# A change to a kernel

A Trainium2 kernel in Tile. Each change is traced through the code before it is run; then its result is given, and at the end why.

## The inputs

From the reference program:

~~~python
D_MODEL = 1024
BATCH = 1
SEQ = 256
DEPTH = 2
HEAD_DIM = 64
DSA_HEADS = 4
DSA_TOPK = 256
IDX_HEADS = 8
IDX_DIM = 32
FOX_HEADS = 6
NSA_HEADS = 6
NSA_KV_GROUPS = 2
NSA_HPG = NSA_HEADS // NSA_KV_GROUPS
NSA_CMP_LEN = 32
NSA_CMP_STRIDE = 16
NSA_SEL_BLOCK = 64
NSA_SEL_N = 16
NSA_WINDOW = 512
NSA_Q_BLOCK = 64
Q_BLOCK = 128
ROPE_THETA = 10000.0
LN_EPS = 1e-5
ALPHA = (2.0 * DEPTH) ** 0.25
BETA = (8.0 * DEPTH) ** -0.25
DSA_W = DSA_HEADS * HEAD_DIM
FOX_W = FOX_HEADS * HEAD_DIM
NSA_W = NSA_HEADS * HEAD_DIM
NSA_KV_W = NSA_KV_GROUPS * HEAD_DIM
MIX_W = DSA_W + FOX_W + NSA_W
IN_WIDTH = sum(w for _, w in IN_SPLITS)
kernel_name = "hybrid_dsa_fox_nsa_parallel_heads"
_drawn_inputs = setup_inputs
def setup_inputs(seed: int = 0) -> dict:
    key = jax.random.key(seed)
    ks = jax.random.split(key, 12)
    D = D_MODEL
    L = NSA_CMP_LEN
    nrm = lambda k, shape, s: jax.random.normal(k, shape, jnp.float32) * s
    return {
        "x": nrm(ks[0], (BATCH, SEQ, D), 1.0),
        "c": nrm(ks[1], (BATCH, D), 1.0),
        "w_ada": nrm(ks[2], (DEPTH, D, 3 * D), 0.1 * D ** -0.5),
        "b_ada": nrm(ks[3], (DEPTH, 3 * D), 0.01),
        "w_in": nrm(ks[4], (DEPTH, D, IN_WIDTH), D ** -0.5),
        "b_f": jax.random.uniform(ks[5], (DEPTH, FOX_HEADS), jnp.float32, 1.0, 4.0),
        "cmp_pe": nrm(ks[6], (DEPTH, 2, L, HEAD_DIM), 0.1),
        "cmp_w1": nrm(ks[7], (DEPTH, 2, L * HEAD_DIM, HEAD_DIM), (L * HEAD_DIM) ** -0.5),
        "cmp_w2": nrm(ks[8], (DEPTH, 2, HEAD_DIM, HEAD_DIM), HEAD_DIM ** -0.5),
        "w_out": nrm(ks[9], (DEPTH, MIX_W, D), BETA * MIX_W ** -0.5),
        "ln_g": 1.0 + nrm(ks[10], (DEPTH, D), 0.01),
        "ln_b": nrm(ks[11], (DEPTH, D), 0.01),
    }
def setup_inputs(seed=0):
    import zlib
    import numpy as np
    out = dict(_drawn_inputs(seed))
    spreads = {}
    factors = {'b_ada': 8.0, 'b_f': 2.689, 'cmp_pe': 8.0, 'ln_g': 4.035, 'ln_b': 3.914}
    for name, (base, spread) in spreads.items():
        noise = np.random.default_rng([zlib.crc32(name.encode()), seed]).standard_normal(out[name].shape)
        drawn = base * np.exp(spread * noise) if base else spread * noise
        out[name] = __import__('jax').numpy.asarray(drawn.astype(out[name].dtype))
    for name, factor in factors.items():
        out[name] = (out[name] * factor).astype(out[name].dtype)
    return out
~~~

## The kernel

This version passes the check below. Parts that the changes do not touch are left out, as marked.

~~~python
import math
from contextlib import ExitStack
import numpy as np
import concourse.bass as bass
import concourse.tile as tile
from concourse import mybir
from concourse._compat import with_exitstack
F32 = mybir.dt.float32
F32R = mybir.dt.float32r
BF16 = mybir.dt.bfloat16
ALU = mybir.AluOpType
AF = mybir.ActivationFunctionType
AX = mybir.AxisListType
PSUM = bass.MemoryType.PSUM
P = 128
S = 256
D = 1024
NK = D // P
DEPTH = 2
HD = 64
NC_CMP = 15
TOPK = 64
ALPHA = (2.0 * DEPTH) ** 0.25
EPS = 1e-5
NEG = -1.0e30
FILL = -3.0e38
TAKEN = -3.4e38
SPLITS = (
# ... lines 29 to 35 left out
COL = {}
# ... lines 37 to 40 left out
IN_WIDTH = _o
NSA_HEAD_ORDER = (0, 3, 1, 4, 2, 5)
NSA_PERM = np.concatenate([np.arange(h * HD, (h + 1) * HD) for h in NSA_HEAD_ORDER])
MIX_PERM = np.concatenate([np.arange(256), 640 + NSA_PERM, np.arange(256, 640)])
VCOLS = np.concatenate([COL[n] for n in ("dsa_v", "nsa_vs", "nsa_vw", "fox_v")])
CHUNKS = {
# ... lines 47 to 51 left out
TILES = [COL["nsa_kc"], COL["nsa_vc"]]
# ... lines 53 to 55 left out
GATE_TILES = [COL["gate"][MIX_PERM][i * P:(i + 1) * P] for i in range(8)]
FIRST = [("AB", "CD")] * 7 + [("AB", "C", "D")]
def stream_plan():
    plan, off = {}, 0
    def put(key, n):
        nonlocal off
        plan[key] = (off, n)
        off += n
# ... lines 64 to 82 left out
PLAN, TOT = stream_plan()
def build_stream(w_ada, w_in, w_out, cmp_w1, cmp_w2):
    out = np.empty((P, TOT), w_in.dtype)
    def put(key, a):
        off, n = PLAN[key]
        out[:, off:off + n] = a.reshape(P, n)
# ... lines 89 to 111 left out
def rope_tables(dim):
    half = dim // 2
    inv = (np.float32(10000.0) ** (-np.arange(half, dtype=np.float32) / np.float32(half))).astype(np.float32)
    ang = np.arange(S, dtype=np.float32)[:, None] * inv[None, :]
    c, s = np.cos(ang), np.sin(ang)
    cf = np.concatenate([c, c], 1).reshape(2, P, dim).transpose(1, 0, 2)
    sf = np.concatenate([-s, s], 1).reshape(2, P, dim).transpose(1, 0, 2)
    return np.ascontiguousarray(cf, np.float32), np.ascontiguousarray(sf, np.float32)
# ... lines 120 to 130 left out
    fill = np.where(causal < 0, FILL, 0.0).astype(np.float32)
# ... lines 132 to 150 left out
def bcast(ap, axis, n):
    return ap.unsqueeze(axis).to_broadcast([*ap.shape[:axis], n, *ap.shape[axis:]])
def stream_order():
    o = []
    def chunk(c, l):
        o.extend((c, l, q) for q in range(4))
    def ada(l, j):
        o.extend(("ada", l, j, h) for h in range(2))
    def adag(l, j):
        o.extend(("ada", l, 2 * j + i, 2) for i in range(2))
    def tiles(l, i):
        o.append(("T", l, i))
# ... lines 163 to 191 left out
        for _, keys in extra:
# ... lines 193 to 196 left out
class Order:
    LAT = dict(P=0.22, A=0.14, V=0.13, G=0.16)
    def __init__(self, caps):
        self.free_at = {e: 0.0 for e in "PAVG"}
        self.caps = dict(caps)
        self.slots = {k: [0.0] * n for k, n in caps.items()}
        self.ev = {}
        self.tasks = []
        self.seq = 0
        self.now = 0.0
        self.room = {}
        self.used = {}
    def spawn(self, gen, prio):
        self.seq += 1
        t = dict(gen=gen, prio=prio, seq=self.seq, ready=self.now, req=None)
        self.tasks.append(t)
        self._next(t)
    def _next(self, t):
        try:
            t["req"] = next(t["gen"])
        except StopIteration:
            self.tasks.remove(t)
    def set(self, *name):
        self.ev[name] = self.now
    def release(self, tag, n=1):
        cls = None
        if isinstance(tag, tuple):
            tag, cls = tag
            self.used[tag, cls] -= n
        self.slots[tag].extend([self.now] * n)
# ... lines 227 to 259 left out
    def _key(t):
        p = t["prio"]
        return (p() if callable(p) else p, t["seq"])
    def run(self):
        while True:
# ... lines 265 to 284 left out
            self._next(t)
def pr(name, l):
    return PR.get(f"{name}{l}", PR.get(name))
def fmm(*cols):
    return sum(max(c, 128) for c in cols) / 600.0
def rmm(cols, n=1):
    return n * cols / 2400.0
def cact(n, ptr=0):
    return 0.08 + 0.00087 * n + 0.093 * ptr
def cvec(n, k=1):
    return k * (0.08 + 0.00107 * n)
def cfast(n, k=1):
    return k * (0.08 + 0.00055 * n)
def cpool(n):
    return 0.1 + 0.0022 * n
RW = [6, 5]
PR = dict(zn='VV', upart=4, ul='VVVV', nrm='AAAA', cord='ABDC', t1q=0, cuts=(0, 512, 1024), oq=(0, 1, 2, 3), tord=(0, 1, 2, 3, 4, 5, 6, 7, 8, 9, 10, 11, 12, 13, 14, 15), gpp=(0, 1), res=-3.5, warm=10, tol=0.1, ada_at=(12, 0.25), adag_at=((0, 0.5), (11, 1)), ow=(512, 256), aff=0, tw=512, nact=((0, 0), (1, 0), (0, 1), (1, 1)), pro='', gp0=(0, 1), gp1=(0, 1), acc=4, s=2, pt=1, o=3, ms=3, side=8, topk=3, idx=2, dec=0.5, cmp=1.2, nsa=1.6, dsa=1.7, fox=1.8, gate=4, gate1=6, ada=6, main=10, ev=0, split=4, nahead=2, acc1=1.5, cmp1=3, dec0=1.45, nsa1=1.6, topk1=6, nsa0=1.3, dec1=0.5, idx1=0.3, tord1=(2, 3, 4, 5, 6, 7, 0, 1, 8, 9, 10, 11, 12, 13, 14, 15), dsa0=1.4, oq0=(1, 0, 2, 3), cmp0=1.2, fox1=1.5, dsa1=1.7, fox0=1.1, oq1=(1, 2, 3, 0), topk0=3, tord0=(0, 1, 2, 3, 4, 5, 6, 7, 8, 9, 10, 11, 12, 13, 14, 15), idx0=2, nrm1='AAAA', nrm0='AAAA', t1q0=0, t1q1=0)
@with_exitstack
def trunk(ctx: ExitStack, tc: tile.TileContext, xT, x, crow, wst, bcol, lncol, lnrow, bf_b, pe_b,
          cst, cstb, selm, out, offs):
    nc = tc.nc
    RAW, WH = RW
    V, A, T, G = nc.vector, nc.scalar, nc.tensor, nc.gpsimd
    con = ctx.enter_context(tc.tile_pool(name="con", bufs=1))
    wp = ctx.enter_context(tc.tile_pool(name="wp", bufs=1))
    act = ctx.enter_context(tc.tile_pool(name="act", bufs=1))
    sm = ctx.enter_context(tc.tile_pool(name="sm", bufs=1))
    pp = ctx.enter_context(tc.tile_pool(name="pp", bufs=1, space=PSUM))
    ctx.enter_context(tc.manual_schedule())
    SB = {"chunk": 3, "roped": 2, "osb": 6, "sg": 4, "p": 4, "pT": 4, "t2k": 3, "iacc": 2, "u": 2}
    CAP = {"abc": 8, "acc": PR["acc"], "s": PR["s"], "pt": PR["pt"], "o": PR["o"], "ms": PR["ms"], "ad": 1}
    od = Order({"b": 8, "wh": WH, **SB})
    uid = [0]
    def nm(s):
        uid[0] += 1
        return f"{s}_{uid[0]}"
    def bank(cls, n=1):
        return ("R", "b", n, cls, CAP[cls])
    def unbank(cls, n=1):
        od.release(("b", cls), n)
    def lock(tag, n=1):
        return ("R", tag, n, None, 0)
    def until(*names):
        return ("U", names)
    def ps(*shape):
        n = int(np.prod(shape))
        t = pp.tile([P, 512], F32, tag="b", name=nm("b"), bufs=8)
        v = t[:, :n]
        if len(shape) == 2:
            v = v.rearrange("p (a b) -> p a b", b=shape[1])
        elif len(shape) == 3:
            v = v.rearrange("p (a b c) -> p a b c", b=shape[1], c=shape[2])
        return v
    def buf(tag, *shape):
        return act.tile([P, *shape], F32, tag=tag, name=nm(tag), bufs=SB[tag])
    def small(shape, name, bufs=2, dt=F32, pool=None):
        return (pool or sm).tile(shape, dt, tag=name, name=nm(name), bufs=bufs)
    c_row = act.tile([P, D], F32, tag="row", name="c_row", bufs=1)
    c_sb = c_row[0:1, :]
    cbc = con.tile([P, D], F32, name="cbc")
    A.dma_start(cbc[:, 512:], crow[:, 512:].to_broadcast([P, 512]))
    nc.sync.dma_start(c_sb, crow)
    ones = act.tile([P, S], F32, tag="f1", name="ones", bufs=1)[0:1, 0:P]
    V.memset(ones, 1.0)
    hot = act.tile([P, 512], BF16, tag="f0", name="hot", bufs=1)
    V.memset(hot, 0.0)
    bcol_sb = con.tile([P, DEPTH, 8, 3], F32, name="bcol_sb")
    A.dma_start(bcol_sb, bcol)
    ident_f = con.tile([P, P], F32, name="ident_f")
    A.dma_start(ident_f, selm)
    cf = con.tile([P, cst.shape[1]], F32, name="cf")
    cb = con.tile([P, cstb.shape[1]], BF16, name="cb")
    xT_sb = act.tile([P, 8, S], F32, tag="mH", name="xT_sb")
    x_sb = act.tile([P, 2, D], F32, tag="x", name="x_sb")
    lncol_sb = con.tile([P, DEPTH, 2, 8], F32, name="lncol_sb")
    G.dma_start(lncol_sb, lncol)
    bf_sb = con.tile([P, DEPTH, 6], F32, name="bf_sb")
    G.dma_start(bf_sb, bf_b.to_broadcast([P, DEPTH, 6]))
    w2_sb = con.tile([P, DEPTH, HD], F32, name="w2_sb")
    pe_sb = con.tile([P, DEPTH, 2, 16], F32, name="pe_sb")
# ... lines 365 to 367 left out
    fixed = {("rope",): (cf[:, :nt], cst[:, :nt]), ("masks",): (cf[:, nt:], cst[:, nt:]), ("cb",): (cb, cstb),
             ("x",): (x_sb, x), ("pe",): (pe_sb, pe_b)}
    for l, (o, n) in enumerate(w2):
        fixed["w2", l] = (w2_sb[:, l, :], wst[:, o:o + n])
    for j in range(8):
        fixed["xt", j] = (xT_sb[:, j, :], xT[:, j, :])
    def cv(name):
        o, shp = offs[name]
        n = int(np.prod(shp))
        v = cf[:, o:o + n]
        if len(shp) == 2:
            v = v.rearrange("p (a b) -> p a b", b=shp[1])
        elif len(shp) == 3:
            v = v.rearrange("p (a b c) -> p a b c", b=shp[1], c=shp[2])
        return v
    cos64, sin64, cos32, sin32 = cv("c64"), cv("s64"), cv("c32"), cv("s32")
    tri, causal, fill, cmask = (cv(k) for k in ("tri", "causal", "fill", "cm"))
    ident = ident_f
    ident_b = cb[:, 0:P]
    diag_b = cb[:, P:2 * P]
    esel_b = cb[0:96, 2 * P:2 * P + 6 * P].rearrange("p (h q) -> p h q", q=P)
    mods = [con.tile([P, 8, 3], F32, name=f"mod{l}") for l in range(DEPTH)]
# ... lines 390 to 394 left out
    def load_more():
        while nload[0] < len(order):
            key = order[nload[0]]
            if key in fixed:
                nc.sync.dma_start(*fixed[key])
                dma[0] += 0.5
                nload[0] += 1
                od.ev["raw", key] = dma[0]
                continue
            if live[0] == RAW:
                return
            o, n = PLAN[key]
            t = wp.tile([P, 1024], F32, tag="raw", name=nm("raw"), bufs=RAW)
# ... lines 408 to 411 left out
            dma[0] = max(dma[0] + n * P * 4 / 0.355e6, issue + 2.2 + n * P * 4 / 0.355e6)
            od.ev["raw", key] = dma[0]
            nload[0] += 1
            live[0] += 1
    def raw_done(n=1):
        live[0] -= n
        slot_at.extend([od.now] * n)
        load_more()
# ... lines 420 to 422 left out
    def split_prio():
        return lambda: (-1 if nsplit[0] - consumed[0] < PR["nahead"] else PR["split"])
    def lo_prio(i):
        return lambda: (-1 if i - consumed[0] < PR["nahead"] else PR["split"])
    def split_hi():
        for key in splits:
            yield until(("raw", key))
            yield lock("wh")
            n = loaded[key].shape[1]
            yield ("A", cact(n))
            h = wp.tile([P, 1024], F32R, tag="wh", name=nm("wh"), bufs=WH)
            A.copy(h[:, :n], loaded[key])
# ... lines 435 to 440 left out
    def split_lo(key, on_pool):
        yield until(("wh", key))
        n = loaded[key].shape[1]
        yield ("G", cpool(n)) if on_pool else ("V", cvec(n) - 0.04)
        raw = loaded.pop(key)
        h = ready[key]
        lo = wp.tile([P, 1024], F32R, tag="wl", name=nm("wl"), bufs=WH)
# ... lines 448 to 455 left out
    def piece(key, n):
        return tuple(v.rearrange("p (k n) -> p k n", n=n) for v in ready[key])
    def piece_done(key):
        del ready[key]
        consumed[0] += 1
        od.release("wh")
    def mm3(o, ah, al, bh, bl, start, stop):
        T.matmul(o, ah, bh, start=start, stop=False)
        T.matmul(o, ah, bl, start=False, stop=False)
        T.matmul(o, al, bh, start=False, stop=stop)
    def spread_c():
        od.ev["crow"] = 2.4
        yield until("crow")
        yield bank("ad")
        yield ("P", 2 * fmm(512))
        pc = ps(512)
        T.matmul(pc, ones, c_sb[:, 0:512], start=True, stop=True)
        yield ("A", cact(512))
        A.copy(cbc[:, 0:512], pc)
        unbank("ad")
        od.set("c")
        yield bank("ad")
        yield ("P", PR["warm"] * 512 / 1200)
        pw = ps(512)
        for i in range(PR["warm"]):
            T.matmul(pw, hot[:, 0:P], hot, start=True, stop=True)
        unbank("ad")
    def ada_gemv(l, j, h):
        key = ("ada", l, j, h)
        yield until(("raw", key), ("c",))
        yield ("V", 1.14)
        w = loaded.pop(key)
        V.scalar_tensor_tensor(w, w, 1.0, cbc, op0=ALU.mult, op1=ALU.mult, accum_out=mods[l][:, j, h:h + 1])
        raw_done()
    def ada_first():
        for j in range(8):
            for h in range(2):
                yield from ada_gemv(0, j, h)
            if j == 0:
                yield ("V", 0.15)
                for i in (0, 2):
                    V.tensor_scalar(bcol_sb[:, :, :, i], bcol_sb[:, :, :, i], 1.0, None, op0=ALU.add)
            yield ("V", 0.1)
            m = mods[0][:, j, 0:2]
            V.tensor_tensor(m, m, bcol_sb[:, 0, j, 0:2], op=ALU.add)
            od.set("mod", 0, j)
    def ada_second():
        for j in range(8):
            for h in range(2):
                yield from ada_gemv(1, j, h)
        yield ("V", 0.6)
        m, ln = mods[1], lncol_sb[:, 0]
        V.tensor_tensor(m[:, :, 0:2], m[:, :, 0:2], bcol_sb[:, 1, :, 0:2], op=ALU.add)
        tmp = small([P, 8], "modt", 1)
        V.tensor_tensor(tmp, ln[:, 1, :], m[:, :, 0], op=ALU.mult)
        V.tensor_tensor(m[:, :, 1], m[:, :, 1], tmp, op=ALU.add)
        V.tensor_tensor(m[:, :, 0], m[:, :, 0], ln[:, 0, :], op=ALU.mult)
        od.set("fold")
    Gr = {}
    def gate_task(l):
# ... lines 516 to 518 left out
        m = mods[l][:, :, 2]
        V.tensor_tensor(m, m, bcol_sb[:, l, :, 2], op=ALU.add)
        Gr[l] = small([P, D], "row", 1, pool=act)
        for n in range(2):
            yield bank("ad")
            yield ("P", 4 * fmm(128))
            rows = ps(4, P)
            for i in range(4):
                T.matmul(rows[:, i, :], mods[l][:, 4 * n + i, 2:3].to_broadcast([P, P]), ident_f, start=True,
                         stop=True)
            yield ("A", cact(512))
            A.copy(Gr[l][:, 512 * n:512 * n + 512], rows.rearrange("p a b -> p (a b)"))
            unbank("ad")
            od.set("grow", l, n)
    def rope(dst, src, nh, dim, t, E=None):
        E = E or V
        cosf, sinf = (cos64, sin64) if dim == 64 else (cos32, sin32)
        hf = dim // 2
        x3 = src.rearrange("p (h d) -> p h d", d=dim)
        d3 = dst.rearrange("p (h d) -> p h d", d=dim)
        tmp = small([P, 384], "ropeg" if E is G else "ropet", 1)
        t3 = tmp[:, :nh * dim].rearrange("p (h d) -> p h d", d=dim)
        E.tensor_tensor(d3, x3, bcast(cosf[:, t, :], 1, nh), op=ALU.mult)
        E.tensor_tensor(t3[:, :, :hf], x3[:, :, hf:], bcast(sinf[:, t, :hf], 1, nh), op=ALU.mult)
        E.tensor_tensor(t3[:, :, hf:], x3[:, :, :hf], bcast(sinf[:, t, hf:], 1, nh), op=ALU.mult)
        E.tensor_tensor(dst, dst, tmp[:, :nh * dim], op=ALU.add)
    def qk_tile(tag):
        return act.tile([P, S], F32, tag=tag, name=nm(tag), bufs=1)
    def to_cols(dst_list, t):
        n = len(dst_list)
        yield bank("pt")
        yield ("P", 0.11 * n)
        pt = ps(n, P)
        for i, (dst, lhs, scale) in enumerate(dst_list):
            T.transpose(pt[:, i, :], lhs, ident)
        yield ("A", n * cact(P))
        for i, (dst, lhs, scale) in enumerate(dst_list):
            d = dst[:, t * P:(t + 1) * P]
            if scale is None:
                A.copy(d, pt[:, i, :])
            else:
                A.mul(d, pt[:, i, :], scale)
        unbank("pt")
    def stats_finish(st, gate=None):
        r = small([P, *st.shape[1:]], f"rinv{len(st.shape)}", 6)
        V.tensor_scalar(r, st, 1e-30, None, op0=ALU.max)
        V.reciprocal(r, r)
        if gate is not None:
            V.tensor_tensor(r, r, gate, op=ALU.mult)
        return r
    def head_exp(so, a, nmx, st, ev, box):
        yield lock("p")
        yield ("V", cvec(128) + cvec(256) - 0.04)
        for t in range(2):
            V.tensor_reduce(nmx[:, t, a:a + 1], so[:, P * t:P * t + P * (t + 1)], axis=AX.X, op=ALU.max, negate=True)
        yield ("A", cact(128, 2) + cact(256, 2) - 0.07)
        p_sb = buf("p", 384)
        for t in range(2):
            A.activation(p_sb[:, P * t:P * t + P * (t + 1)], so[:, P * t:P * t + P * (t + 1)], AF.Exp,
                         bias=nmx[:, t, a:a + 1], accum_out=st[:, t, a:a + 1])
        unbank("s")
        box.append(p_sb)
        od.set(*ev)
    def head_pt(l, p_sb, r, a, ev, out_):
        for t in range(2):
            n = P * (t + 1)
            blk = p_sb[:, P * t:P * t + n]
            eng = pr("nrm", l)[2 * a + t]
            yield (eng, {"A": cact(n, 1), "V": 0.06 + cfast(n), "G": cpool(n)}[eng])
            if eng == "A":
                A.mul(blk, blk, r[:, t, a:a + 1])
            elif eng == "V":
                V.tensor_scalar(blk, blk, r[:, t, a:a + 1], None, op0=ALU.mult)
            else:
                G.tensor_tensor(blk, blk, r[:, t, a:a + 1].to_broadcast([P, n]), op=ALU.mult)
        yield bank("pt")
        yield lock("pT")
        yield ("P", 0.33)
        pt = ps(3, P)
        for i in range(3):
            T.transpose(pt[:, i, :], p_sb[:, P * i:P * i + P], ident)
        od.release("p")
        yield ("A", cact(384) - 0.04)
        pT = buf("pT", 384)
        A.copy(pT, pt.rearrange("p a b -> p (a b)"))
        unbank("pt")
        out_.append(pT)
        od.set(*ev)
    def attn_pair(l, qT, kT, vs, obox, first, last, mask=None, cum=None, gate=None, prio=1):
        yield until(("raw", ("cb",)))
        yield bank("s", 2)
        yield ("P", 2 * fmm(128, 256) + (0.35 if mask is not None else 0.24) + (0.35 if cum is not None else 0))
        sp = [ps(384) for _ in range(2)]
        for t in range(2):
            nk = P * (t + 1)
            for a in range(2):
                r = slice(64 * a, 64 * a + 64)
                T.matmul(sp[a][:, P * t:P * t + nk], qT[r, t * P:(t + 1) * P], kT[r, :nk], start=True, stop=False,
                         skip_group_check=True)
            for a in range(2):
                so = sp[a][:, P * t:P * t + nk]
                if cum is not None:
                    T.matmul(so, esel_b[:, cum[1] + a, :], cum[0][:, :nk], start=False, stop=False,
                             skip_group_check=True)
                if mask is not None:
                    T.matmul(so, ident_b, mask[:, P * t:P * t + nk], start=False, stop=True, skip_group_check=True)
                else:
                    T.matmul(so[:, nk - P:], ident_b, diag_b, start=False, stop=True, skip_group_check=True)
        nmx = small([P, 2, 2], "nmx", 6)
        st = small([P, 2, 2], "st", 6)
        evs = [(nm("exp"),) for _ in range(2)]
        ps_ = [[], []]
        for a in range(2):
            od.spawn(head_exp(sp[a], a, nmx, st, evs[a], ps_[a]), prio)
        yield until(*evs)
        yield ("V", 0.35 + (0.12 if gate is not None else 0))
        r = stats_finish(st, gate)
        evs = [(nm("head"),) for _ in range(2)]
        outs = [[], []]
        for a in range(2):
            od.spawn(head_pt(l, ps_[a][0], r, a, evs[a], outs[a]), prio)
        yield until(*evs)
        yield ("P", fmm(128, 256))
        if first:
            obox.append(ps(S))
        O = obox[0]
        for kt in range(2):
            for a in range(2):
                T.matmul(O[64 * a:64 * a + 64, P * kt:], vs(a, kt), outs[a][0][:, 256 * kt:256 + 128 * kt],
                         start=(first and kt == 0), stop=(last and kt == 1), skip_group_check=True)
        od.release("pT", 2)
    def layer(l, uH, uL):
        iw_sb = small([P, 2, 8], "iw", 1)
        f_sb = small([P, 2, 6], "f", 1)
        g_sb = small([P, 2, 18], "g", 1)
        gates = g_sb.rearrange("p t (b h) -> p t b h", h=6)
        vall = act.tile([P, 2, 704], F32, tag="vall", name=nm("vall"), bufs=1)
        iqT = [qk_tile("q0"), qk_tile("q1")]
        ikT = qk_tile("q2")
        dqT = [qk_tile("q3"), qk_tile("q4")]
        dkT = qk_tile("q5")
# ... lines 660 to 663 left out
        def gate_sig(t):
            yield ("V", 0.39)
            V.tensor_scalar(g_sb[:, t, :], g_sb[:, t, :], 1.0, None, op0=ALU.add)
            V.reciprocal(g_sb[:, t, :], g_sb[:, t, :])
            od.set("g", l, t)
        def evac_A(t, pa, cls):
            yield lock("chunk")
            yield ("A", cact(320) + cact(192) + cact(18))
            ca = buf("chunk", 512)
            A.copy(ca[:, :320], pa[:, :320])
            A.copy(vall[:, t, 0:192], pa[:, 320:512])
            A.activation(g_sb[:, t, :], pa[:, 302:320], AF.Exp, scale=-1.0)
            unbank(cls)
            od.set("va", l, t)
            od.spawn(gate_sig(t), 2)
            yield until(("raw", ("rope",)))
            yield lock("roped")
            yield ("V", 0.2 + cvec(288, 3) + 0.1 + cvec(128))
            V.tensor_scalar(iw_sb[:, t, :], ca[:, 288:296], float(np.float32(8 ** -0.5)), None, op0=ALU.mult)
            V.tensor_tensor(f_sb[:, t, :], ca[:, 296:302], bf_sb[:, l, :], op=ALU.add)
            rp = buf("roped", 384)
            rope(rp[:, :288], ca[:, :288], 9, 32, t)
            ik4 = small([P, 4, 32], "ik4", 2)
            V.tensor_copy(ik4, bcast(rp[:, 256:288], 1, 4))
            od.release("chunk")
            od.set("f", l, t)
            yield from to_cols([(iqT[0], rp[:, 0:128], None), (iqT[1], rp[:, 128:256], None), (ikT, ik4, None)], t)
            od.release("roped")
            od.set("idx", l, t)
        def evac_B(t, pa, cls):
            yield lock("chunk")
            yield ("A", cact(320) + cact(192))
            ca = buf("chunk", 512)
            A.copy(ca[:, :320], pa[:, :320])
            A.copy(vall[:, t, 192:384], pa[:, 320:512])
            unbank(cls)
            od.set("vb", l, t)
            yield until(("raw", ("rope",)))
            yield lock("roped")
            onp = "B" in pr("pro", l)
            yield ("G", cpool(320) * 4.2 + 0.3) if onp else ("V", cvec(320, 3) + 0.1 + cvec(128))
            rp = buf("roped", 384)
            rope(rp[:, :320], ca[:, :320], 5, 64, t, G if onp else V)
            dk2 = small([P, 2, 64], "dk2", 2)
            (G if onp else V).tensor_copy(dk2, bcast(rp[:, 256:320], 1, 2))
            od.release("chunk")
            yield from to_cols([(dqT[0], rp[:, 0:128], 0.125), (dqT[1], rp[:, 128:256], 0.125), (dkT, dk2, None)], t)
            od.release("roped")
            od.set("dsa", l, t)
        def evac_C(t, pa, cls):
            yield lock("chunk")
            yield ("A", 2 * cact(256))
            ca = buf("chunk", 512)
            A.copy(ca[:, :256], pa[:, :256])
            A.copy(vall[:, t, 384:640], pa[:, 256:512])
            unbank(cls)
            od.set("vc", l, t)
            yield until(("raw", ("rope",)))
            yield lock("roped")
            yield ("G", cpool(256) * 4.2) if "C" in pr("pro", l) else ("V", cvec(256, 3) + 0.1)
            rp = buf("roped", 384)
            rope(rp[:, :256], ca[:, :256], 4, 64, t, G if "C" in pr("pro", l) else V)
            od.release("chunk")
            yield from to_cols([(ksT, rp[:, 0:128], None), (kwT, rp[:, 128:256], None)], t)
            od.release("roped")
            od.set("nsk", l, t)
        def raw_q(ca, t):
            yield from to_cols([(nrT[i], ca[:, P * i:P * i + P], 0.125) for i in range(3)], t)
            od.release("chunk")
            od.set("nsr", l, t)
        def evac_D(t, pa, cls):
            yield lock("chunk")
            yield ("A", cact(384) + cact(64))
            ca = buf("chunk", 512)
            A.copy(ca[:, :384], pa[:, :384])
            A.copy(vall[:, t, 640:704], pa[:, 384:448])
            unbank(cls)
            od.set("vd", l, t)
            yield until(("raw", ("rope",)))
            yield lock("roped")
            yield ("G", cpool(384) * 4.2) if "D" in pr("pro", l) else ("V", cvec(384, 3) + 0.1)
            rp = buf("roped", 384)
            rope(rp, ca[:, :384], 6, 64, t, G if "D" in pr("pro", l) else V)
            od.spawn(raw_q(ca, t), 1)
            yield from to_cols([(nqT[i], rp[:, P * i:P * i + P], 0.125) for i in range(3)], t)
            od.release("roped")
            od.set("nsq", l, t)
        EV = dict(A=evac_A, B=evac_B, C=evac_C, D=evac_D)
        mask = small([P, 384], "dmask", 1, dt=BF16)
        def idx_acc(acc, rl, hp, t, nk, ev):
            yield ("V", cvec(nk, 2) + 0.22)
            for a in range(2):
                h = hp + 4 * a
                V.scalar_tensor_tensor(acc, rl[:, a, :], iw_sb[:, t, h:h + 1],
                                       fill[:, 2 * P - nk:] if h == 0 else acc, op0=ALU.mult, op1=ALU.add)
            od.release("t2k")
            od.set(*ev)
        def indexer(t):
            yield until(("idx", l, 0), ("idx", l, 1), ("raw", ("masks",)))
            yield lock("iacc")
            nk = P * (t + 1)
            acc = buf("iacc", S)[:, :nk]
            evs = []
            for hp in range(4):
                yield bank("ms")
                yield lock("t2k")
                yield ("P", fmm(nk, nk))
                sp = ps(2, nk)
                r = slice(32 * hp, 32 * hp + 32)
                for a in range(2):
                    T.matmul(sp[:, a, :], iqT[a][r, t * P:(t + 1) * P], ikT[r, :nk], start=True, stop=True,
                             skip_group_check=True)
                yield ("A", cact(2 * nk))
                rl = buf("t2k", 2, S)[:, :, :nk]
                A.activation(rl, sp, AF.Relu)
                unbank("ms")
                evs.append((nm("ia"),))
                if hp:
                    yield until(evs[hp - 1])
                od.spawn(idx_acc(acc, rl, hp, t, nk, evs[hp]), pr("idx", l))
            yield until(*evs)
            od.set("scored", l, t)
            od.spawn(topk(acc, t, nk), pr("topk", l))
        def topk(acc, t, nk):
            for r in range(TOPK // 8):
                yield ("V", 2 * (0.13 + 0.00107 * nk))
                m8 = small([P, 8], "m8", 4)
                V.max(m8, acc)
                V.match_replace(acc, m8, acc, TAKEN)
            yield ("V", cvec(nk) + cfast(nk))
            V.tensor_scalar(acc, acc, TAKEN, NEG, op0=ALU.not_equal, op1=ALU.mult)
            V.tensor_tensor(mask[:, P * t:P * t + nk], acc, causal[:, 2 * P - nk:], op=ALU.add)
            od.release("iacc")
            od.set("mask", l, t)
        cum = small([96, S], "cum", 1, dt=BF16)
        def decay():
            yield until(("f", l, 0), ("f", l, 1), ("raw", ("masks",)))
            ax = small([P, 2, 6], "fx1", 1)
            e = small([P, 2, 6], "fx2", 1)
            u1 = small([P, 2, 6], "fx3", 1)
            lg = small([P, 2, 6], "fx4", 1)
            d = small([P, 2, 6], "fx5", 1)
            yield ("V", 0.1)
            V.scalar_tensor_tensor(ax, f_sb, -1.0, f_sb, op0=ALU.mult, op1=ALU.max)
            yield ("A", 0.25)
            A.activation(e, ax, AF.Exp, scale=-1.0)
            G.memset(cum, 0.0)
            yield ("V", 0.1)
            V.tensor_scalar(u1, e, 1.0, None, op0=ALU.add)
            yield ("A", 0.25)
            A.activation(lg, u1, AF.Ln)
            yield ("V", 1.07)
            V.scalar_tensor_tensor(d, u1, -1.0, e, op0=ALU.add, op1=ALU.subtract)
            V.reciprocal(u1, u1)
            V.tensor_tensor(d, d, u1, op=ALU.mult)
            V.tensor_tensor(lg, lg, d, op=ALU.subtract)
            V.scalar_tensor_tensor(lg, f_sb, 0.0, lg, op0=ALU.min, op1=ALU.subtract)
            yield bank("ms")
            yield ("P", fmm(256, 128))
            cps = ps(S)[0:6, :]
            T.matmul(cps, lg[:, 0, :], tri, start=True, stop=False, skip_group_check=True)
            T.matmul(cps[:, P:], lg[:, 1, :], tri[:, :P], start=False, stop=True, skip_group_check=True)
            yield ("A", cact(256))
            A.copy(cum[0:6, :], cps)
            yield lock("t2k")
            yield ("V", 0.9)
            rem = buf("t2k", S)[0:6, :]
            V.tensor_tensor(rem, cps, cum[0:6, :], op=ALU.subtract)
            unbank("ms")
            V.tensor_copy(cum[32:38, :], rem)
            V.tensor_tensor(cum[64:70, :], rem, cum[32:38, :], op=ALU.subtract)
            od.release("t2k")
            od.set("cum", l)
        def finish_pair(i, box):
            yield lock("osb")
            yield ("A", cact(256))
            osb[i] = buf("osb", S)
            A.copy(osb[i], box[0])
            unbank("o")
            od.set("o", l, i)
        def dsa_pair(i, prio):
            yield until(("va", l, 0), ("va", l, 1), ("dsa", l, 0), ("dsa", l, 1), ("mask", l, 0), ("mask", l, 1))
            yield bank("o")
            box = []
            yield from attn_pair(l, dqT[i], dkT, lambda a, kt: vall[:, kt, 0:64], box, True, True, mask=mask, prio=prio)
            yield from finish_pair(i, box)
        kv = small([P, 2, 3, S], "kv", 1, pool=act)
# ... lines 851 to 854 left out
        def evac_kv(i, acc):
            yield ("A", 4 * cact(256))
            for g in range(2):
                A.copy(kv[0:64, i, g, :], acc[64 * g:64 * g + 64, :])
                A.copy(kv[64:128, i, g, 0:S - 1], acc[64 * g:64 * g + 64, 1:S])
            if i == 0:
                A.copy(kv[:, :, 2, 0:32].rearrange("p i (m r) -> p i m r", r=2)[:, :, :, 0], pe_sb[:, l])
            unbank("acc")
            od.set("kv", l, i)
        def compress():
            yield until(("raw", ("pe",)), ("raw", ("w2", 1)), ("kv", l, 0), ("kv", l, 1), ("raw", ("w1", l, 0)), ("raw", ("w1", l, 1)))
            yield bank("ms")
            w1s = [loaded.pop(("w1", l, i)).rearrange("p (m h) -> p m h", h=HD) for i in range(2)]
            for m0 in range(0, 16, 4):
                yield ("P", 0.62)
                if m0 == 0:
                    hps = ps(3, NC_CMP)
                for m in range(m0, m0 + 4):
                    for i in range(2):
                        rhs = kv[:, i, :, 2 * m:2 * m + 225:16]
                        T.matmul(hps[64 * i:64 * i + 64], w1s[i][:, m, :], rhs, start=(m == 0), stop=(m == 15),
                                 skip_group_check=True)
            raw_done(2)
            hb = small([P, 1], "hb", 1)
# ... lines 879 to 883 left out
            yield ("A", 0.1)
            A.copy(hb, hps[:, 2, 0:1])
            yield ("V", 0.15)
            V.tensor_scalar(ht, hps[:, 0:2, :], hb, None, op0=ALU.add)
            unbank("ms")
            yield ("A", 0.15)
            A.activation(he, ht, AF.Exp, scale=-1.0)
            yield ("V", 0.85)
            V.tensor_scalar(he, he, 1.0, None, op0=ALU.add)
            V.reciprocal(he, he)
            V.tensor_tensor(hid[:, :, :, :NC_CMP], bcast(ht, 2, 3), bcast(he, 2, 3), op=ALU.mult)
            yield bank("ms", 2)
            yield ("P", fmm(1, 1, 1))
            kc_ps = ps(NC_CMP)
            for g in range(2):
                T.matmul(kc_ps[64 * g:64 * g + 64, :], w2_sb[0:64, l, :], hid[0:64, g, 0, :NC_CMP], start=True,
                         stop=True, skip_group_check=True)
            vc_ps = ps(2, HD)
            for g in range(2):
                T.matmul(vc_ps[0:96, g, :], hid[64:128, g], w2_sb[64:128, l, :], start=True, stop=True,
                         skip_group_check=True)
            yield ("A", 0.5)
            for g in range(2):
                A.copy(kc_sb[64 * g:64 * g + 64, g, :], kc_ps[64 * g:64 * g + 64, :])
            A.copy(vc_sb, vc_ps[0:96])
            unbank("ms", 2)
            od.set("kc", l)
        def cmp_scores(t):
            yield until(("kc", l), ("nsr", l, t), ("g", l, t))
            yield bank("ms")
            yield ("P", fmm(1, 1, 1))
            sc = ps(3, 2, NC_CMP)
            for j in range(3):
                T.matmul(sc[:, j], nrT[j][:, t * P:(t + 1) * P], kc_sb, start=True, stop=True, skip_group_check=True)
            pc = small([P, 2, 3, 32], "pc", 2)
            G.memset(pc, 0.0)
# ... lines 920 to 922 left out
            for g in range(2):
                V.tensor_tensor(pv[:, 3 * g:3 * g + 3], sc[:, :, g, :], bcast(cmask[:, t, 0, :NC_CMP], 1, 3),
                                op=ALU.add)
            unbank("ms")
            V.tensor_reduce(mx, pv, axis=AX.X, op=ALU.max)
            V.tensor_tensor(pv, pv, bcast(mx, 2, NC_CMP), op=ALU.subtract)
# ... lines 929 to 931 left out
            V.tensor_tensor(pv, pv, bcast(cmask[:, t, 1, :NC_CMP], 1, 6), op=ALU.mult)
            V.tensor_reduce(mx, pv, axis=AX.X, op=ALU.add)
            r = stats_finish(mx, gates[:, t, 0, :])
            V.tensor_tensor(pc.rearrange("p g j c -> p (g j) c")[:, :, :NC_CMP], pv, bcast(r, 2, NC_CMP),
                            op=ALU.mult)
            yield bank("ms")
            yield ("P", 0.22)
            pt = ps(2, P)
            for g in range(2):
                T.transpose(pt[0:96, g, :], pc[:, g], ident)
            yield ("A", cact(256))
            A.copy(pcT[0:96, :, t * P:(t + 1) * P], pt[0:96])
            unbank("ms")
            od.set("cmp", l, t)
        def nsa_pair(j, prio):
            yield until(*[(e, l, t) for e in ("nsq", "nsk", "g", "va", "vb") for t in range(2)])
            yield bank("o")
            box = []
            for b, kT in ((1, ksT), (2, kwT)):
# ... lines 951 to 954 left out
            yield until(("cmp", l, 0), ("cmp", l, 1))
            yield ("P", fmm(256))
            O = box[0]
            for g in range(2):
                r = slice(32 * j, 32 * j + NC_CMP)
                T.matmul(O[64 * g:64 * g + 64, :], vc_sb[r, g, :], pcT[r, g, :], start=False, stop=True,
                         skip_group_check=True)
            yield from finish_pair(2 + j, box)
        fT = {}
        def evac_fox(i, acc):
            p, q = divmod(i - 2, 2)
            yield ("A", cact(256))
            t = qk_tile(f"f{i}")
            if q == 0:
                A.copy(t, acc)
            else:
                A.mul(t, acc, 0.125)
            unbank("acc")
            fT[p, q] = t
            od.set("fx", l, i)
        def fox_pair(i, prio):
            yield until(*[(e, l, t) for e in ("vb", "vc", "vd") for t in range(2)])
            yield until(("cum", l), ("fx", l, 2 + 2 * i), ("fx", l, 3 + 2 * i))
            yield bank("o")
            box = []
            yield from attn_pair(l, fT[i, 1], fT[i, 0],
                                 lambda a, kt: vall[:, kt, 320 + 128 * i + 64 * a:384 + 128 * i + 64 * a], box,
                                 True, True, cum=(cum, 2 * i), prio=prio)
            yield from finish_pair(5 + i, box)
        mix = []
        def out_gate(i, acc):
            yield lock("sg")
            yield ("A", cact(256))
            sg = buf("sg", S)
            A.activation(sg, acc, AF.Tanh, scale=0.5)
            yield ("V", cvec(256))
            V.scalar_tensor_tensor(sg, sg, 1.0, acc, op0=ALU.add, op1=ALU.mult)
            unbank("acc")
            yield until(("o", l, i), *([("aff", 0), ("aff", 1)] if l else []))
            if not mix:
                mix.extend(act.tile([P, 8, S], F32R, tag=tag, name=nm(tag)) for tag in ("mH", "mL"))
            mH, mL = mix
            yield ("V", cvec(256))
            V.scalar_tensor_tensor(sg, sg, 0.5, osb[i], op0=ALU.mult, op1=ALU.mult)
            od.release("osb")
            yield ("A", cact(256))
            A.copy(mH[:, i, :], sg)
            yield ("V", cvec(256))
            V.tensor_tensor(mL[:, i, :], sg, mH[:, i, :].bitcast(F32), op=ALU.subtract)
            od.release("sg")
            od.set("m", l, i)
        def proj_tok(c, t_outer=False):
            n = len(CHUNKS[c])
            yield bank("acc", 2)
            accs = [ps(n) for _ in range(2)]
            units = [(t, q) for t in range(2) for q in range(4)] if t_outer else \
                    [(t, q) for q in range(4) for t in range(2)]
            for t, q in units:
# ... lines 1013 to 1015 left out
                for k in (2 * q, 2 * q + 1):
                    ts = slice(t * P, (t + 1) * P)
                    mm3(accs[t], uH[:, k, ts], uL[:, k, ts], h[:, k % 2, :], lo[:, k % 2, :], k == 0, k == 7)
                if t == 1:
# ... lines 1020 to 1022 left out
        def proj_col(i, evac):
            yield bank("acc")
            acc = ps(S)
            key = ("T", l, i)
            yield until(("w", key))
            for hh in range(2):
                yield ("P", rmm(S, 12))
                h, lo = piece(key, P)
                for k in range(4 * hh, 4 * hh + 4):
                    mm3(acc, h[:, k, :], lo[:, k, :], uH[:, k, :], uL[:, k, :], k == 0, k == 7)
            piece_done(key)
            od.spawn(evac(acc), 0)
        for t in (1, 0):
            od.spawn(indexer(t), pr("idx", l))
        od.spawn(decay(), pr("dec", l))
        od.spawn(compress(), pr("cmp", l))
        for t in range(2):
            od.spawn(cmp_scores(t), pr("cmp", l))
        for j in range(3):
            od.spawn(nsa_pair(j, pr("nsa", l) + 0.01 * j), pr("nsa", l) + 0.01 * j)
        for i in range(2):
            od.spawn(dsa_pair(i, pr("dsa", l) + 0.01 * i), pr("dsa", l) + 0.01 * i)
        for i in range(3):
            od.spawn(fox_pair(i, pr("fox", l) + 0.01 * i), pr("fox", l) + 0.01 * i)
        od.spawn(gate_task(l), PR["gate1" if l else "gate"])
        if l == 0:
            yield bank("abc", 8)
            accs = {c: [ps(len(CHUNKS[c])) for t in range(2)] for c in "ABCD"}
            for j in range(8):
                yield until(("uk", j))
                for grp in FIRST[j]:
# ... lines 1054 to 1058 left out
                    for cc in grp:
                        cs = slice(0, n) if cc == grp[0] else slice(n, n + len(CHUNKS[cc]))
                        for t in range(2):
                            ts = slice(t * P, (t + 1) * P)
                            mm3(accs[cc][t], uH[:, j, ts], uL[:, j, ts], h[:, cs], lo[:, cs], j == 0, j == 7)
                    piece_done(key)
# ... lines 1065 to 1072 left out
        evac = [evac_kv] * 2 + [evac_fox] * 6
        for i in pr("tord", l):
            yield from proj_col(i, lambda acc, i=i: evac[i](i, acc) if i < 8 else out_gate(i - 8, acc))
        stats = small([P, 2, 4, 6], "bn", 1)
        def resid(t, o, w, acc):
            yield until(("grow", l, o // 512))
            yield lock("t2k")
            xs = x_sb[:, t, o:o + w]
            yield ("V", cvec(w))
            tmp = buf("t2k", 512)[:, :w]
            V.tensor_tensor(tmp, acc, Gr[l][:, o:o + w], op=ALU.mult)
            unbank("acc")
            yield ("V", cvec(w, 2))
            V.scalar_tensor_tensor(xs, xs, ALPHA, tmp, op0=ALU.mult, op1=ALU.add)
            for i in range(0, w, 256):
                V.bn_stats(stats[:, t, (o + i) // 256, :], xs[:, i:i + 256])
            od.release("t2k")
            if o + w < D:
                return
# ... lines 1092 to 1098 left out
            V.bn_aggr(mv, stats[:, t].rearrange("p n s -> p (n s)"))
            V.tensor_scalar(ve, mv[:, 1:2], EPS, None, op0=ALU.add)
            od.set("res", l, t)
            od.spawn(rsqrt(t, ve, rs, rm, tq), -3)
            if l + 1 < DEPTH:
# ... lines 1104 to 1109 left out
                for q in range(2):
                    xs = x_sb[:, t, 512 * q:512 * q + 512]
                    if PR["zn"][q] == "A":
                        yield ("A", cact(512, 1))
                        A.activation(xs, xs, AF.Identity, bias=nb, scale=tq)
                    else:
# ... lines 1116 to 1121 left out
            else:
                cuts = PR["cuts"]
                for i, (o0, o1) in enumerate(zip(cuts, cuts[1:])):
                    od.spawn(tail(t, o0, o1, mu, tq, i), -2)
        def tail_first(mu, tq):
            nb = small([P, 1], "nb", 2)
            yield until(("rs", l, 0))
            yield ("V", 0.08)
            V.scalar_tensor_tensor(nb, mu, -1.0, tq, op0=ALU.mult, op1=ALU.mult)
            for h in range(2):
                xs = x_sb[:, 0, 512 * h:512 * h + 512]
                yield ("A", cact(512, 2))
                A.activation(xs, xs, AF.Identity, bias=nb, scale=tq)
                od.spawn(tail_pool(xs, h), 6)
        def tail_pool(xs, h):
            for i, op in enumerate((ALU.mult, ALU.add)):
                yield ("G", cpool(512))
                G.tensor_tensor(xs, xs, rows[l][i][:, 512 * h:512 * h + 512], op=op)
            nc.sync.dma_start(out[:, 0, 512 * h:512 * h + 512], xs)
        def rsqrt(t, ve, rs, rm, tq):
            yield ("A", 0.5)
            A.activation(rs, ve, AF.Ln)
            A.activation(rs, rs, AF.Exp, scale=-0.5)
            A.mul(rm[:, 0:1], rs, -0.5)
            A.mul(rm[:, 1:2], rs, 1.5)
            yield ("V", 0.54)
            V.scalar_tensor_tensor(tq, rs, rs, ve, op0=ALU.mult, op1=ALU.mult)
            V.tensor_scalar(tq, tq, rm[:, 0:1], rm[:, 1:2], op0=ALU.mult, op1=ALU.add)
            od.set("rs", l, t)
        def tail(t, o0, o1, mu, tq, i):
            xs = x_sb[:, t, o0:o1]
            yield ("V", cvec(o1 - o0))
            V.scalar_tensor_tensor(xs, xs, mu, rows[l][0][:, o0:o1], op0=ALU.subtract, op1=ALU.mult)
            yield until(("rs", l, t))
            yield ("V", cvec(o1 - o0))
            V.scalar_tensor_tensor(xs, xs, tq, rows[l][1][:, o0:o1], op0=ALU.mult, op1=ALU.add)
            (A if i % 2 else nc.sync).dma_start(out[:, t, o0:o1], xs)
        if l + 1 == DEPTH:
            ln_rows(l)
        for n in range(2):
            w = PR["ow"][n]
            oq = pr("oq", l)
            for t in range(2):
                both = t == 1 and w < 512 and pr("t1q", l)
                accs = []
                for i in range(512 // w):
# ... lines 1168 to 1193 left out
    def u_tiles(l):
        uHs[l] = act.tile([P, 8, S], F32R, tag="uH", name=nm("uH"), bufs=1)
        uLs[l] = act.tile([P, 8, S], F32R, tag="uL", name=nm("uL"), bufs=1)
# ... lines 1197 to 1227 left out
    def u_part(q, i, pt, u, t):
        j = 4 * q + i
        sc, sh = mods[1][:, j, 0:1], mods[1][:, j, 1:2]
        if i < PR["upart"]:
            yield ("A", cact(128, 2))
            A.activation(u[:, i, :], pt[:, i, :], AF.Identity, bias=sh, scale=sc)
        else:
            yield ("V", 0.18 + 0.00107 * 128)
            V.tensor_scalar(u[:, i, :], pt[:, i, :], sc, sh, op0=ALU.mult, op1=ALU.add)
        od.set("up", t, q, i)
    def u_block(q, pt, t):
# ... lines 1239 to 1247 left out
        E = PR["ul"][2 * t + q]
        yield (E, cvec(512) if E == "V" else cpool(512))
        (V if E == "V" else G).tensor_tensor(uL1[:, 4 * q:4 * q + 4, ts], u, uH1[:, 4 * q:4 * q + 4, ts].bitcast(F32), op=ALU.subtract)
# ... lines 1251 to 1253 left out
    def ln_rows(l):
        both = act.tile([P, 2, D], F32, tag="uL" if l else "mL", name=nm("lnr"), bufs=1)
        rows[l] = [both[:, i, :] for i in range(2)]
        for i in range(2):
            nc.sync.dma_start(both[:, i, :], lnrow[l, i:i + 1, :].to_broadcast([P, D]))
        od.ev["lnr", l] = od.now + 5
    def affine(t):
        yield until(("res", 0, 0), ("res", 0, 1), ("zn", t, 1), ("ub", t, 0), ("ub", t, 1))
        if 0 not in rows:
            ln_rows(0)
        yield until(("lnr", 0))
        for h in range(2):
            sl = slice(512 * h, 512 * h + 512)
            xs = x_sb[:, t, sl]
            for i, op in enumerate((ALU.mult, ALU.add)):
                yield ("G", cpool(512))
                G.tensor_tensor(xs, xs, rows[0][i][:, sl], op=op)
        od.set("aff", t)
    def stream():
        yield from layer(0, uHs[0], uLs[0])
        yield until(("u", 1, 0))
        yield from layer(1, uHs[1], uLs[1])
# ... lines 1276 to 1304 left out
def kernel(**inputs):
# ... lines 1306 to 1310 left out
    for name, a in host.items():
        arrays[f"in_{name}_dram"] = a
        args[name] = nc.dram_tensor(f"in_{name}_dram", a.shape, mybir.dt.from_np(a.dtype), kind="ExternalInput").ap()
    args["out"] = nc.dram_tensor("out_0_dram", (P, 2, D), F32, kind="ExternalOutput").ap()
# ... lines 1315 to 1320 left out
~~~

## The check

Each version is built for the chip and then run in the instruction-level simulator with its race detector on. The run must end, and the outputs must be finite and agree with the reference within bounds. A version can fail by a data race, a semaphore race, a deadlock, NaN or inf, wrong values, a read of memory that it has not written, or a refusal by the build. The simulator fills memory that was never written with NaN and refuses most reads of bytes that still belong to an earlier tile. Tile gives a tile its slot at its first write; tiles of one tag take their slots in the order in which the code first writes them, while other ready work may be reordered; a deadlock over slots is found when the kernel is built. The race detector takes semaphore waits and drains, with what follows from them, as order. Queue order serves between TensorE's matmuls and transposes, except in the row-tile case below; on another engine it does not order a compute instruction's write after an earlier compute instruction's read, whatever the distance. It also counts as data races, when nothing orders them, two engines on one PSUM bank and 32-partition quadrant, reads included; two matmuls from different row tiles of one tiling mode into one bank and quadrant; and two Pool instructions in which different Q7 cores both read or both write the same 16 partitions, the cores being counted from each operand's start partition. A wait on an engine's compute instruction covers its earlier compute instructions. Most reads of SBUF or PSUM bytes last written under another tensor's name are refused, padding included.

## Change 1, to the kernel above

~~~diff
--- before.py
+++ after.py
@@ -750,12 +750,15 @@
             od.set("nsq", l, t)
         EV = dict(A=evac_A, B=evac_B, C=evac_C, D=evac_D)
         mask = small([P, 384], "dmask", 1, dt=BF16)
-        def idx_acc(acc, rl, hp, t, nk, ev):
-            yield ("V", cvec(nk, 2) + 0.22)
-            for a in range(2):
-                h = hp + 4 * a
-                V.scalar_tensor_tensor(acc, rl[:, a, :], iw_sb[:, t, h:h + 1],
-                                       fill[:, 2 * P - nk:] if h == 0 else acc, op0=ALU.mult, op1=ALU.add)
+        def idx_acc(acc, rl, hps, t, nk, before, ev):
+            if before:
+                yield until(before)
+            for i, hp in enumerate(hps):
+                yield ("V", cvec(nk, 2) + 0.11)
+                for a in range(2):
+                    h = hp + 4 * a
+                    V.scalar_tensor_tensor(acc, rl[:, i, a, :], iw_sb[:, t, h:h + 1],
+                                           fill[:, 2 * P - nk:] if h == 0 else acc, op0=ALU.mult, op1=ALU.add)
             od.release("t2k")
             od.set(*ev)
         def indexer(t):
@@ -763,24 +766,27 @@
             yield lock("iacc")
             nk = P * (t + 1)
             acc = buf("iacc", S)[:, :nk]
+            per = 1
             evs = []
-            for hp in range(4):
-                yield bank("ms")
-                yield lock("t2k")
-                yield ("P", fmm(nk, nk))
-                sp = ps(2, nk)
-                r = slice(32 * hp, 32 * hp + 32)
+            for h0 in range(0, 4, 2 * per):
+                yield bank("ms", 2)
+                yield lock("t2k", 2)
+                yield ("P", 0.6 + 0.35 * t)
+                sps = [ps(per, 2, nk) for _ in range(2)]
                 for a in range(2):
-                    T.matmul(sp[:, a, :], iqT[a][r, t * P:(t + 1) * P], ikT[r, :nk], start=True, stop=True,
-                             skip_group_check=True)
-                yield ("A", cact(2 * nk))
-                rl = buf("t2k", 2, S)[:, :, :nk]
-                A.activation(rl, sp, AF.Relu)
-                unbank("ms")
-                evs.append((nm("ia"),))
-                if hp:
-                    yield until(evs[hp - 1])
-                od.spawn(idx_acc(acc, rl, hp, t, nk, evs[hp]), pr("idx", l))
+                    for i in range(2 * per):
+                        r = slice(32 * (h0 + i), 32 * (h0 + i) + 32)
+                        T.matmul(sps[i // per][:, i % per, a, :], iqT[a][r, t * P:(t + 1) * P], ikT[r, :nk],
+                                 start=True, stop=True, skip_group_check=True)
+                for i in range(2):
+                    yield ("A", cact(2 * nk))
+                    rl = buf("t2k", per, 2, nk)
+                    A.activation(rl, sps[i], AF.Relu)
+                    unbank("ms")
+                    before = evs[-1] if evs else None
+                    evs.append((nm("ia"),))
+                    hps = [h0 + per * i + j for j in range(per)]
+                    od.spawn(idx_acc(acc, rl, hps, t, nk, before, evs[-1]), pr("idx", l))
             yield until(*evs)
             od.set("scored", l, t)
             od.spawn(topk(acc, t, nk), pr("topk", l))
~~~

### Trace

**Step 1. The diff, hunk by hunk.**
- Hunk 1 (`idx_acc`): takes a list `hps` and an event `before`. It reads `rl[:, i, a, :]` and `iw_sb[:, t, h:h+1]`, writes `acc` (tag `iacc`), and releases one `t2k`.
- Hunk 2 (`indexer`): the loop becomes `h0` in `range(0, 4, 2)` with `per = 1`. Each trip takes two `ms` banks, two `t2k` locks and two PSUM tiles `ps(1, 2, nk)` of tag `b`. It issues four matmuls over two row slices of `iqT`/`ikT` and two Relu activations into `buf("t2k", 1, 2, nk)`. The wait on the previous accumulation moves into `idx_acc`.

**Step 2. Shapes.** `ps(1, 2, nk)` gives `n = 256` for t=0 and `n = 512` for t=1. Both fit the `[P, 512]` tile, viewed as `[128, 1, 2, nk]`. Each matmul output `sps[i][:, 0, a, :]` has 128 or 256 fp32 columns inside one bank. `rl` is `[128, 1, 2, nk]`, the shape of `sps[i]`. It takes at most 2 KiB per partition, equal to the earlier `buf("t2k", 2, S)` and to `buf("t2k", 512)` in `resid`, so the tag does not grow. The Relu stays on ScalarE, from PSUM to SBUF, in fp32.

**Step 3. Matmul indices.**
- Trip h0=0 issues (a=0, i=0, rows 0:32, `sps[0]` columns 0:nk), (a=0, i=1, rows 32:64, `sps[1]` 0:nk), (a=1, i=0, rows 0:32, `sps[0]` nk:2nk), (a=1, i=1, rows 32:64, `sps[1]` nk:2nk).
- Trip h0=2 does the same with rows 64:96 and 96:128.
- `hps = [h0 + i]`, so `sps[i]` holds rows `32*(h0+i)` and is paired with hp = h0+i. Heads are hp + 4a: {0,4}, {1,5}, {2,6}, {3,7}. This matches `iqT[0]` holding `rp[:, 0:128]` and `iqT[1]` holding `rp[:, 128:256]`.
- `ikT` comes from `ik4`, four copies of the key, so every 32-row slice holds it. The starts 0, 32, 64 and 96 are the tile positions that the Trainium skill, "TensorE: Matmul & The Clock Gate", lists.

**Step 4. Do two row tiles write one bank?** The Trainium skill, "PSUM — Partial Sum Buffer", states that different row tiles may not access the same bank at the same time. Here `i // per = i`, so `sps[0]` receives only rows `32*h0` and `sps[1]` only rows `32*(h0+1)`. The two tiles are separate `pp.tile([P, 512], ...)` allocations, live together, each a full bank. The interleave alternates banks, and each bank sees one row tile. When a bank passes to the next trip, the new tile waits on the release of the old one. That release follows the Relu read, which itself waited on both matmuls of that tile.

**Step 5. Do the written-bits spoil a result?** Every matmul has `start=True, stop=True`. The a=1 matmul clears the bits of the whole bank but leaves the data, and nothing accumulates afterwards. Columns 0:nk survive. The Relu reads exactly the 2·nk columns that the two matmuls wrote, so no unwritten PSUM is read.

**Step 6. Accumulation order.** `evs` runs ia0, ia1 (trip 0), then ia2, ia3 (trip 1). `before = evs[-1]` is taken before the append, so it is None, ia0, ia1, ia2. `until(before)` builds `("U", (before,))` with a one-element tuple as the name, the key that `od.set(*ev)` stores. The first emitted op is h=0, which reads `fill` and writes `acc`; every later op reads `acc`. The summation order 0,4,1,5,2,6,3,7 equals the old one, so the scores and the top-k selection are bit-identical. `topk` starts after `until(*evs)` on all four events.

**Step 7. Lock counts.** Per trip: `bank("ms", 2)` against two `unbank("ms")`, and `lock("t2k", 2)` against two `idx_acc` tasks that release one each. Both balance. CAP `ms` = 3 and `t2k` = 3 admit a request of 2. `_unblock` and `run` are left out; requests of 2 exist elsewhere in the printed code as `bank("ms", 2)` and `release("pT", 2)`.

**Step 8. Can the ordering model block for ever?** An indexer holds 2 `ms` while waiting for 2 `t2k`.
- `idx_acc` holds one `t2k` and needs only V and its predecessor, which is already spawned. The removed `until(evs[hp - 1])` is replaced by this chain.
- The two indexers cannot both hold 2 of 3 `ms`. The second waits at `bank` holding only `iacc` (cap 2).
- `decay` holds 1 `ms` and waits for 1 `t2k`. An indexer holding 2 `t2k` already owns its banks and proceeds to release.
- `resid` holds `t2k` and needs only V. It runs after all `out_gate` work, of which `out_gate` 0 and 1 follow `topk`.
- `compress` holds 1 `ms` through P, A and V steps, unbanks, then asks for 2 while holding none. `cmp_scores` likewise.
- On the eight `b` slots: layer 0's `abc` banks are released in `evac_*` after `lock("chunk")`. Chunk holders wait on `roped` and `pt`. The indexers start only after both `idx` events, so a `pt` bank has already been obtainable. Their banks return once `t2k` frees.

No cycle closes on the printed lines.

**Step 9. Do model locks match Tile slots?** Tag `t2k` has 3 slots. The model counts a lock from before the first write until the last reader is emitted. Trip 1's first `rl` is emitted only after two tokens are free, so at most 3 tiles are live in emission order. Example: rl0 and rl1 live, `decay`'s `rem` as third; trip 1 waits until two are released. For tag `b`, `ps` is called after `bank`, both tiles are first written within the same step, and `unbank` follows the emitted Relu. Every slot wait thus points to a reader emitted earlier, and `manual_schedule` is entered.

**Step 10. Neighbours on the engines.** ScalarE reads `sps[i]` as its only non-TensorE user; VectorE reads `rl` from SBUF. While the Relu reads `sps[0]`, TensorE may still write `sps[1]`, which is another bank. The VectorE chain on `acc` is a tile dependency on one tile. Its inputs `rl`, `acc`, `fill` and `iw_sb` all start at partition 0. The shifted emission times alter interleaving elsewhere, but each other task keeps its own locks and events.

**Step 11. Weighing.** No fault follows from the printed lines. The riskiest new access is the interleaving of matmuls from two row tiles, closed by `sps[i // per]` with `per = 1`, which gives each row tile its own bank. The remaining doubt is a block in the unseen ordering code under the doubled requests. The version is expected to pass.

Verdict before the run: it passes the check (chance of passing: 85 in 100).

### Result

The version passed the check. It also gave the right result on a Trainium2 chip.

## Why change 1 passed

A near version failed with a data race:

~~~text
PsumBankConflict: PSUM bank conflict (core 0): PE WRITE(b_209_939) and the earlier PE WRITE(b_209_939) both use PSUM bank 1, partitions 0-31, and nothing orders them: the earlier instruction is PE instruction #368 and engine PE is only synchronized with PE instructions through #347. PSUM collision: two Tensor Engine matmuls from different row tiles (stationary operands at SBUF partitions 0 and 32, tiling mode 32x128) write the same PSUM bank quadrant (partitions 0-127 and 0-127) without ordering. The PE array runs different row tiles of one tiling mode concurrently; on trn2 this is NRT error 1004 (PSUM_COLLISION) at 4 or more fp32 columns per matmul and silently wrong sums at 1-2 columns.
[cut]
~~~

From that version to this one:

~~~diff
--- before.py
+++ after.py
@@ -767,10 +767,10 @@
             nk = P * (t + 1)
             acc = buf("iacc", S)[:, :nk]
-            per = 2 - t
+            per = 1
             evs = []
             for h0 in range(0, 4, 2 * per):
                 yield bank("ms", 2)
                 yield lock("t2k", 2)
-                yield ("P", 1.0)
+                yield ("P", 0.6 + 0.35 * t)
                 sps = [ps(per, 2, nk) for _ in range(2)]
                 for a in range(2):
@@ -780,5 +780,5 @@
                                  start=True, stop=True, skip_group_check=True)
                 for i in range(2):
-                    yield ("A", cact(512))
+                    yield ("A", cact(2 * nk))
                     rl = buf("t2k", per, 2, nk)
                     A.activation(rl, sps[i], AF.Relu)
~~~

The riskiest place is the interleaved score matmuls in `indexer`, whose stationary operands `iqT[a][r, ...]` are 32-row slices, hence different row tiles. The Trainium skill, "PSUM — Partial Sum Buffer", states that different row tiles may not access one bank at the same time and that software must order them; the message states the same rule.

`per = 1` keeps it right: `sps[i // per]` becomes `sps[i]`, so each full-bank tile receives only rows `32 * (h0 + i)` onward, for both values of `a`. The original loop was protected alike, with one slice `r` per `ps(2, nk)` tile.

The near version has `per = 2 - t`. For t=1 this equals 1. For t=0 it is 2: one trip, `i` from 0 to 3, and `sps[0]` of shape `(2, 2, 128)` fills 512 columns. Then i=0 (rows 0:32) and i=1 (rows 32:64) both write `sps[0]` back to back, with only queue order between them. This matches the message: two PE writes to `b_209_939`, stationary operands at partitions 0 and 32, tiling mode 32x128. The pair is likely the a=0 one. At 128 columns per matmul, message and skill page predict error 1004 on a chip; no chip run of that version is shown.

The trace in hindsight. Step 4 decided it, through `i // per = i`, one row tile per bank.

Step 7 lists `release("pT", 2)` among "requests of 2"; it is a release, and `head_pt` takes `lock("pT")` singly. Step 8 says "`cmp_scores` likewise" after a request for 2 banks; its second request is `bank("ms")`, one bank. Neither changes the outcome.

Steps 7 and 8 rested on left-out lines: most of the body of `run`, the code that grants requests (the name `_unblock` in step 7 appears nowhere in the printed code), the spawning of `evac_A` to `evac_D` and of `resid`. The pass settles the open doubt of step 11: the doubled `ms` and `t2k` requests do not block the ordering code.

To carry over. When a change packs or interleaves matmuls whose operands are 32-row slices at different start partitions, map each slice to its PSUM tile for every loop value. No bank quadrant may receive two row tiles of one tiling mode with only queue order between them.
